# A change to a kernel

A Trainium2 kernel in Tile for eight cores. Each change is traced through the code before it is run; then its result is given, and at the end why.

## The inputs

From the reference program:

~~~python
D_MODEL = 1024
BATCH = 1
SEQ = 512
DEPTH = 1
HEAD_DIM = 128
DSA_HEADS = 4
MOBA_HEADS = 4
IDX_HEADS = 8
IDX_DIM = 64
DSA_TOPK_MAX = 256
MOBA_BLOCK = 256
MOBA_TOPK = 3
D_FF = -(-8 * D_MODEL // 768) * 256
ROPE_THETA = 10000.0
EPS = 1e-6
NEG = -1e30
DSA_Q_BLOCK = 128
MOBA_Q_BLOCK = 32
DSA_W = DSA_HEADS * HEAD_DIM
MOBA_W = MOBA_HEADS * HEAD_DIM
IN_SIZES = (DSA_W, DSA_W, DSA_W, IDX_HEADS * IDX_DIM, IDX_DIM, IDX_HEADS,
            MOBA_W, MOBA_W, MOBA_W, D_MODEL, D_MODEL)
IN_W = sum(IN_SIZES)
N_MOD = 6
kernel_name = "hybrid_dsa_moba_gated_block"
_drawn_inputs = setup_float32
def setup_float32(seed: int = 0) -> dict:
    key = jax.random.key(0)
    ks = jax.random.split(key, 16)
    f32 = jnp.float32
    def w(k, shape, fan_in):
        return jax.random.normal(k, shape, f32) * fan_in ** -0.5
    def gain(k, shape):
        return 1.0 + 0.02 * jax.random.normal(k, shape, f32)
    return {
        "x": jax.random.normal(ks[0], (BATCH, SEQ, D_MODEL), f32),
        "c": jax.random.normal(ks[1], (BATCH, D_MODEL), f32),
        "w_mod": w(ks[2], (DEPTH, D_MODEL, N_MOD * D_MODEL), D_MODEL),
        "b_mod": 0.02 * jax.random.normal(ks[3], (DEPTH, N_MOD * D_MODEL), f32),
        "g_mix_norm": gain(ks[4], (DEPTH, D_MODEL)),
        "g_ffn_norm": gain(ks[5], (DEPTH, D_MODEL)),
        "w_in": w(ks[6], (DEPTH, D_MODEL, IN_W), D_MODEL),
        "g_q_dsa": gain(ks[7], (DEPTH, HEAD_DIM)),
        "g_k_dsa": gain(ks[8], (DEPTH, HEAD_DIM)),
        "g_q_moba": gain(ks[9], (DEPTH, HEAD_DIM)),
        "g_k_moba": gain(ks[10], (DEPTH, HEAD_DIM)),
        "w_br_dsa": w(ks[11], (DEPTH, DSA_W, D_MODEL), DSA_W),
        "w_br_moba": w(ks[12], (DEPTH, MOBA_W, D_MODEL), MOBA_W),
        "w_out": w(ks[13], (DEPTH, D_MODEL, D_MODEL), D_MODEL),
        "w_gate_up": w(ks[14], (DEPTH, D_MODEL, 2 * D_FF), D_MODEL),
        "w_down": w(ks[15], (DEPTH, D_FF, D_MODEL), D_FF),
    }
def setup_float32(seed=0):
    import zlib
    import numpy as np
    out = dict(_drawn_inputs(seed))
    spreads = {}
    factors = {'g_mix_norm': 7.535,
     'g_ffn_norm': 4.032,
     'g_q_dsa': 8.0,
     'g_k_dsa': 8.0,
     'g_q_moba': 8.0,
     'g_k_moba': 8.0}
    for name, (base, spread) in spreads.items():
        noise = np.random.default_rng([zlib.crc32(name.encode()), seed]).standard_normal(out[name].shape)
        drawn = base * np.exp(spread * noise) if base else spread * noise
        out[name] = __import__('jax').numpy.asarray(drawn.astype(out[name].dtype))
    for name, factor in factors.items():
        out[name] = (out[name] * factor).astype(out[name].dtype)
    return out
def setup_inputs():
    return {k: jnp.asarray(v).astype(jnp.bfloat16) for k, v in setup_float32(0).items()}
~~~

## The kernel

This version passes the check below.

~~~python
import numpy as np
import ml_dtypes
import concourse.bass as bass
from concourse import mybir
BF = mybir.dt.bfloat16
F32 = mybir.dt.float32
ALU = mybir.AluOpType
AF = mybir.ActivationFunctionType
AX = mybir.AxisListType
RG = [list(range(8))]
NEG = -1e30
EPS = 1e-6
S, D = 512, 1024
def input_shard_spec():
    return {}
def _rope(dim):
    inv = np.float32(10000.0) ** (-np.arange(0, dim, 2, dtype=np.float32) / np.float32(dim))
    ang = np.arange(S, dtype=np.float32)[:, None] * inv[None, :].astype(np.float32)
    return np.cos(ang).astype(np.float32), np.sin(ang).astype(np.float32)
def _consts():
    ch, sh = _rope(128)
    ci, si = _rope(64)
    rope = np.stack([ch.reshape(4, 128, 64), sh.reshape(4, 128, 64)]).transpose(2, 1, 0, 3).astype(np.float32)
    ir = np.zeros((8, 128, 2, 64), np.float32)
    cm = np.zeros((8, 128, 256), np.float32)
    sel = np.zeros((8, 128, 4, 128), np.float32)
    fl = np.zeros((8, 128, 8), np.float32)
    f2 = np.zeros((8, 2, 128), np.float32)
    for r in range(8):
        rows = slice(64 * r, 64 * r + 64)
        for g in range(2):
            ir[r, 64 * g:64 * g + 64, 0] = np.concatenate([ci[rows], ci[rows]], 1)
            ir[r, 64 * g:64 * g + 64, 1] = np.concatenate([-si[rows], si[rows]], 1)
        for half in range(2):
            for i in range(64):
                q = 64 * r + i
                key = half * 256 + np.arange(256)
                cm[r, half * 64 + i] = np.where(key <= q, np.float32(-1e-30) * key, NEG)
        if r < 4:
            for half in range(2):
                for par in range(2):
                    for i in range(64):
                        sel[r, half * 64 + i, half * 2 + par, par * 64 + i] = 1.0
        f2[r, 0 if r < 4 else 1] = 1.0
        fl[r, :, r] = 1.0
    tri = np.where(np.arange(128)[None, :] <= np.arange(128)[:, None], 0.0, NEG)
    bf = ml_dtypes.bfloat16
    matb = np.stack([np.eye(128), tri], axis=1).astype(bf)
    return rope, ir, matb, cm, sel.astype(bf), fl, f2.astype(bf)
def kernel(tc, ins, outs):
    nc = tc.nc
    with tc.sbuf_pool(name="sb", bufs=1) as sb, tc.psum_pool(name="ps", bufs=1) as pp:
        _body(tc, nc, ins, outs[0], sb, pp)
def _body(tc, nc, ins, out, sb, pp):
    V, A, G, T, SY = nc.vector, nc.scalar, nc.gpsimd, nc.tensor, nc.sync
    rope_c, ir_c, matb_c, cm_c, sel_c, fl_c, f2_c = _consts()
    rope_d = nc.inline_tensor(rope_c, name="rope_tab")
    ir_d = nc.inline_tensor(ir_c, name="ir_tab")
    matb_d = nc.inline_tensor(matb_c, name="matb_tab")
    cm_d = nc.inline_tensor(cm_c, name="cm_tab")
    sel_d = nc.inline_tensor(sel_c, name="sel_tab")
    fl_d = nc.inline_tensor(fl_c, name="fl_tab")
    f2_d = nc.inline_tensor(f2_c, name="f2_tab")
    pid = nc.partition_id()
    TAGS = {"wgu": "widx", "wd": "wqkv", "m1": "hf", "m2": "rope", "x1a": "cg", "x1": "sg"}
    def st(shape, dt, name):
        return sb.tile(list(shape), dt, name=name, tag=TAGS.get(name, name))
    def rot(shape, dt, name, bufs):
        return sb.tile(list(shape), dt, name=name, tag=name, bufs=bufs)
    NB = {"q": 4, "l": 2, "c": 2}
    def ps(tag, dt=F32, n=512, name="ps"):
        return pp.tile([128, n], dt, name=name, tag=tag, bufs=NB[tag])
    w_in = ins["w_in"][0].rearrange("(k p) n -> p k n", p=128)
    w_mod = ins["w_mod"][0].rearrange("(k p) n -> p k n", p=128)
    w_gu = ins["w_gate_up"][0].rearrange("(k p) n -> p k n", p=128)
    mod1f = st([128, 8, 2], F32, "mod1f")
    mod2f = st([128, 8, 4], F32, "mod2f")
    Hh = st([128, 8, 8, 64], BF, "Hh")
    Hl = st([128, 8, 8, 64], BF, "Hl")
    kk = st([128, 8, 2, 64], BF, "kk")
    gr = st([128, 2, 8, 64], BF, "gr")
    ma = st([128, 8, 256], BF, "ma")
    orr = st([128, 8, 64], BF, "orr")
    H2 = st([128, 8, 8, 64], BF, "H2")
    X1 = st([128, 8, 64], F32, "X1")
    ar2 = st([128, 8, S], BF, "ar2")
    AR = [t[:].rearrange("p a b c -> p a (b c)") for t in (Hh, Hl)] + [ar2[:]]
    OUT = H2[:].rearrange("p a b c -> p (a b c)").rearrange("p (j r c) -> p j r c", j=4, r=8)
    recv = [mod1f, mod2f, Hh, Hl, kk, gr, ma, orr, H2, X1, ar2]
    small = st([24, 128], BF, "small")
    for i, nm in enumerate(("c", "g_mix_norm", "g_ffn_norm")):
        SY.dma_start(out=small[8 * i:8 * i + 8, :], in_=ins[nm][0].rearrange("(k p) -> k p", p=128))
    matb = st([128, 2, 128], BF, "matb")
    SY.dma_start(out=matb[:], in_=matb_d[:, :, :])
    xo = st([64, D], BF, "xo")
    A.dma_start(out=xo[:], in_=ins["x"][0][bass.ds(pid * 64, 64), :])
    gqk = st([2, 256], BF, "gqk")
    for i, nm in enumerate(("g_q_dsa", "g_q_moba", "g_k_dsa", "g_k_moba")):
        A.dma_start(out=gqk[i % 2:i % 2 + 1, 128 * (i // 2):128 * (i // 2) + 128], in_=ins[nm][:, :])
    f2 = st([2, 128], BF, "f2")
    A.dma_start(out=f2[:], in_=f2_d[bass.ds(pid, 1), :, :].rearrange("a p s -> p (a s)"))
    wm1 = st([128, 8, 256], BF, "wm1")
    SY.dma_start(out=wm1[:], in_=w_mod[:, :, bass.ds(pid * 256, 256)])
    bm = st([1, 768], BF, "bm")
    SY.dma_start(out=bm[:, 0:256], in_=ins["b_mod"][:, bass.ds(pid * 256, 256)])
    SY.dma_start(out=bm[:, 256:768], in_=ins["b_mod"][:, bass.ds(pid * 512 + 2048, 512)])
    ir = st([128, 2, 64], F32, "ir")
    SY.dma_start(out=ir[:], in_=ir_d[bass.ds(pid, 1), :, :, :].rearrange("a p s c -> p (a s) c"))
    widx = st([128, 8, 584], BF, "widx")
    SY.dma_start(out=widx[:], in_=w_in[:, :, 1536:2120])
    rope = st([128, 4, 2, 64], F32, "rope")
    SY.dma_start(out=rope[:], in_=rope_d[:, :, :, :])
    cm = st([128, 256], F32, "cm")
    SY.dma_start(out=cm[:], in_=cm_d[bass.ds(pid, 1), :, :].rearrange("a p s -> p (a s)"))
    hoff = pid * 128 + (pid // 4) * 1608
    wqkv = st([128, 8, 3, 128], BF, "wqkv")
    for i in range(3):
        SY.dma_start(out=wqkv[:, :, i, :], in_=w_in[:, :, bass.ds(hoff + 512 * i, 128)])
    sel = st([128, 4, 128], BF, "sel")
    SY.dma_start(out=sel[:], in_=sel_d[bass.ds(pid, 1), :, :, :].rearrange("a p s c -> p (a s) c"))
    fl = st([128, 8], F32, "fl")
    SY.dma_start(out=fl[:], in_=fl_d[bass.ds(pid, 1), :, :].rearrange("a p s -> p (a s)"))
    wg = st([128, 2, 8, 128], BF, "wg")
    wm2 = st([128, 8, 512], BF, "wm2")
    wbr = st([128, 8, D], BF, "wbr")
    wo = st([128, 8, D], BF, "wo")
    def gate(tiles, src):
        for t in tiles:
            A.copy(t, src)
    def load_mid():
        for i in range(2):
            SY.dma_start(out=wg[:, i, :, :], in_=w_in[:, :, bass.ds(pid * 128 + (3656 + 1024 * i), 128)])
        for i in range(2):
            SY.dma_start(out=wm2[:, 4 * i:4 * i + 4, :], in_=w_mod[:, 4 * i:4 * i + 4, bass.ds(pid * 512 + 2048, 512)])
        for i, nm in enumerate(("w_br_dsa", "w_br_moba")):
            v = ins[nm][0].rearrange("(k p) n -> p k n", p=128)
            for j in range(2):
                SY.dma_start(out=wbr[:, 4 * i + 2 * j:4 * i + 2 * j + 2, :], in_=v[:, 2 * j:2 * j + 2, :])
        v = ins["w_out"][0].rearrange("(k p) n -> p k n", p=128)
        for i in range(4):
            SY.dma_start(out=wo[:, 2 * i:2 * i + 2, :], in_=v[:, 2 * i:2 * i + 2, :])
    def load_late(wgu, wd):
        for i in range(2):
            SY.dma_start(out=wgu[:, i, :, :], in_=w_gu[:, :, bass.ds(pid * 352 + 2816 * i, 352)])
        wdv = ins["w_down"][0].rearrange("(r q) n -> q r n", q=352)
        for m in range(3):
            n = 128 if m < 2 else 96
            SY.dma_start(out=wd[0:n, m, :, :], in_=wdv[m * 128:m * 128 + n, :, bass.ds(pid * 128, 128)])
    I32 = mybir.dt.int32
    def rsqrt(dst, src, eps, tmp, iters=3):
        xe, t = tmp
        V.tensor_scalar(xe, src, eps, None, ALU.add)
        V.tensor_scalar(dst.bitcast(I32), xe.bitcast(I32), -0.5, float(0x5f3759df), ALU.mult, ALU.add)
        for _ in range(iters):
            V.tensor_tensor(t, dst, dst, ALU.mult)
            V.scalar_tensor_tensor(t, t, -0.5, xe, ALU.mult, ALU.mult)
            V.scalar_tensor_tensor(dst, t, 1.5, dst, ALU.add, ALU.mult)
    ident = matb[:, 0, :]
    oneb = st([128, 128], BF, "oneb")
    V.memset(oneb[:], 1.0)
    col = tc.collective(replica_groups=RG, shared_outs=[t[:] for t in recv], sems=14)
    with col as cc:
        sems = iter(cc.sems)
        def gather(dst, src, repeat=None, rearrange=None):
            s = next(sems)
            kw = dict(repeat=repeat) if repeat else dict(rearrange=rearrange)
            cc.remote_dma_broadcast_einops(dst, src, remote_sem=s, **kw)
            cc.wait_inc(s, 16, acquire=[dst])
        ss = st([64, 2], F32, "ss")
        scr = st([64, 512], BF, "scr")
        scr2 = st([64, 512], BF, "scr2")
        A.activation(scr[:], xo[:, 0:512], AF.Square, accum_out=ss[:, 0:1])
        V.scalar_tensor_tensor(scr2[:], xo[:, 512:1024], 1.0, xo[:, 512:1024], ALU.mult, ALU.mult, accum_out=ss[:, 1:2])
        ssum = st([64, 1], F32, "ssum")
        V.tensor_tensor(ssum[:], ss[:, 0:1], ss[:, 1:2], ALU.add)
        rstd = st([64, 1], F32, "rstd")
        rt = st([64, 2], F32, "rt")
        rsqrt(rstd[:], ssum[:], D * EPS, (rt[:, 0:1], rt[:, 1:2]))
        dgf = st([64, 64], F32, "dgf")
        dgh = st([64, 64], BF, "dgh")
        dgl = st([64, 64], BF, "dgl")
        V.tensor_scalar(dgf[:], ident[0:64, 0:64], rstd[:], float(D) ** 0.5, ALU.mult, ALU.mult)
        V.tensor_copy(dgh[:], dgf[:])
        V.tensor_tensor(dgl[:], dgf[:], dgh[:], ALU.subtract)
        px = ps("l", name="px")
        for k in range(8):
            T.matmul(px[:, 64 * k:64 * k + 64], xo[:, 128 * k:128 * k + 128], dgh[:], start=True, stop=False)
            T.matmul(px[:, 64 * k:64 * k + 64], xo[:, 128 * k:128 * k + 128], dgl[:], start=False, stop=True)
        pt = ps("c", BF, 32, "pt")
        T.transpose(pt[:, 0:24], small[:], ident[0:24, 0:24])
        sm = st([128, 24], F32, "sm")
        V.tensor_copy(sm[:], pt[:, 0:24])
        th = st([128, 8], F32, "th")
        A.activation(th[:], sm[:, 0:8], AF.Tanh, scale=0.5)
        V.tensor_scalar(th[:], th[:], 0.5, 0.5, ALU.mult, ALU.add)
        silu = st([128, 8], F32, "silu")
        V.tensor_tensor(silu[:], th[:], sm[:, 0:8], ALU.mult)
        shl = st([128, 8, 2], BF, "shl")
        V.tensor_copy(shl[:, :, 0], silu[:])
        V.tensor_tensor(shl[:, :, 1], silu[:], shl[:, :, 0], ALU.subtract)
        one0 = st([1, 2], BF, "one0")
        V.memset(one0[:, 0:1], 1.0)
        V.memset(one0[:, 1:2], 0.0)
        def modpart(w, nb, b0, full, name):
            pm = ps("c", F32, 2 * nb, "pm")
            for j in range(nb):
                for k in range(8):
                    T.matmul(pm[:, 2 * j:2 * j + 2], w[:, k, 128 * j:128 * j + 128], shl[:, k, :],
                             start=k == 0, stop=False)
                T.matmul(pm[:, 2 * j:2 * j + 2], bm[0:1, b0 + 128 * j:b0 + 128 * j + 128], one0[:],
                         start=False, stop=True)
            mine = st([128, nb], F32, name)
            V.reduce_sum(mine[:], pm[:].rearrange("p (j two) -> p j two", two=2), axis=AX.X)
            gather(full[:], mine[:], repeat="R p f -> S p R f")
            return full[:].rearrange("p r j -> p (r j)")
        mod1 = modpart(wm1, 2, 0, mod1f, "mod1m")
        am = st([128, 8], F32, "am")
        V.scalar_tensor_tensor(am[:], mod1[:, 8:16], 1.0, sm[:, 8:16], ALU.add, ALU.mult)
        hf = st([128, 8, 64], F32, "hf")
        hh = st([128, 8, 64], BF, "hh")
        hl = st([128, 8, 64], BF, "hl")
        for q in range(2):
            sl = slice(4 * q, 4 * q + 4)
            for k in range(4 * q, 4 * q + 4):
                V.tensor_scalar(hf[:, k, :], px[:, 64 * k:64 * k + 64], am[:, k:k + 1], mod1[:, k:k + 1], ALU.mult, ALU.add)
            A.copy(hh[:, sl, :], hf[:, sl, :])
        for q in range(2):
            sl = slice(4 * q, 4 * q + 4)
            V.tensor_tensor(hl[:, sl, :], hf[:, sl, :], hh[:, sl, :], ALU.subtract)
        gather(Hh[:], hh[:], repeat="R p c f -> S p R c f")
        pk = ps("c", F32, 72, "pk")
        for c, src in ((0, hh), (1, hl)):
            for k in range(8):
                for g in range(2):
                    T.matmul(pk[64 * g:64 * g + 64, :], src[:, k, :], widx[:, k, 512:584],
                             start=(c == 0 and k == 0), stop=(c == 1 and k == 7))
        pq = ps("l", F32, 256, "pq")
        for c, src in ((0, hh), (1, hl)):
            for k in range(8):
                for g in range(2):
                    T.matmul(pq[64 * g:64 * g + 64, :], src[:, k, :], widx[:, k, 256 * g:256 * g + 256],
                             start=(c == 0 and k == 0), stop=(c == 1 and k == 7))
        ka = st([64, 64], F32, "ka")
        kb = st([64, 64], F32, "kb")
        khl = st([64, 4, 64], BF, "khl")
        V.memset(khl[:, 3, :], 0.0)
        V.tensor_tensor(ka[:], pk[0:64, 0:64], ir[0:64, 0, :], ALU.mult)
        V.tensor_tensor(kb[:].rearrange("p (a f) -> p a f", a=2), pk[0:64, 0:64].rearrange("p (a f) -> p a f", a=2)[:, ::-1, :],
                        ir[0:64, 1, :].rearrange("p (a f) -> p a f", a=2), ALU.mult)
        V.tensor_tensor(ka[:], ka[:], kb[:], ALU.add)
        V.tensor_copy(khl[:, 0:2, :], ka[:].unsqueeze(1).to_broadcast([64, 2, 64]))
        V.tensor_tensor(khl[:, 2, :], ka[:], khl[:, 0, :], ALU.subtract)
        ptk = ps("c", BF, 128, "ptk")
        for i in range(2):
            T.transpose(ptk[:, 64 * i:64 * i + 64], khl[:, 2 * i:2 * i + 2, :].rearrange("p a f -> p (a f)"), ident[0:64, 0:64])
        kt = st([128, 2, 64], BF, "kt")
        V.tensor_copy(kt[:].rearrange("p a f -> p (a f)"), ptk[:])
        gather(kk[:], kt[:], repeat="R p c f -> S p R c f")
        gather(Hl[:], hl[:], repeat="R p c f -> S p R c f")
        wabs = st([128, 8], F32, "wabs")
        wsgn = st([128, 8], F32, "wsgn")
        A.activation(wabs[:], pk[:, 64:72], AF.Abs, scale=(8 ** -0.5) * (64 ** -0.5))
        A.activation(wsgn[:], pk[:, 64:72], AF.Sign)
        qa = st([128, 4, 64], F32, "qa")
        qb = st([128, 4, 64], F32, "qb")
        pq3 = pq[:].rearrange("p (h f) -> p h f", h=4)
        V.tensor_tensor(qa[:], pq3, ir[:, 0, :].unsqueeze(1).to_broadcast([128, 4, 64]), ALU.mult)
        for a in range(2):
            V.tensor_tensor(qb[:, :, 32 * a:32 * a + 32], pq3[:, :, 32 - 32 * a:64 - 32 * a],
                            ir[:, 1, 32 * a:32 * a + 32].unsqueeze(1).to_broadcast([128, 4, 32]), ALU.mult)
        V.tensor_tensor(qa[:], qa[:], qb[:], ALU.add)
        qhl = st([128, 4, 2, 64], BF, "qhl")
        A.copy(qhl[:, :, 0, :], qa[:])
        V.tensor_tensor(qhl[:, :, 1, :], qa[:], qhl[:, :, 0, :], ALU.subtract)
        ptq = ps("c", BF, 512, "ptq")
        for h in range(4):
            T.transpose(ptq[:, 128 * h:128 * h + 128], qhl[:, h, :, :].rearrange("p a f -> p (a f)"), ident)
        qT = st([128, 4, 128], BF, "qT")
        V.tensor_copy(qT[:, 0:2, :].rearrange("p a f -> p (a f)"), ptq[:, 0:256])
        A.copy(qT[:, 2:4, :].rearrange("p a f -> p (a f)"), ptq[:, 256:512])
        score = st([128, 256], F32, "score")
        prev = cm
        for hp in range(4):
            pl = ps("l", name="pl")
            for e in range(2):
                h = hp + 4 * e
                for c in range(2):
                    for half in range(2):
                        T.matmul(pl[64 * half:64 * half + 64, 256 * e:256 * e + 256], qT[:, hp, 64 * e:64 * e + 64],
                                 kk[:, 4 * half:4 * half + 4, c, :], start=c == 0, stop=c == 1)
            for e in range(2):
                h = hp + 4 * e
                rl = rot([128, 256], F32, "rl", 3)
                A.activation(rl[:], pl[:, 256 * e:256 * e + 256], AF.Relu, scale=wabs[:, h:h + 1])
                V.scalar_tensor_tensor(score[:], rl[:], wsgn[:, h:h + 1], prev[:], ALU.mult, ALU.add)
                prev = score
        so = st([128, 128], F32, "so")
        wk = st([128, 256], F32, "wk")
        src = score
        for r in range(16):
            V.max(so[:, 8 * r:8 * r + 8], src[:])
            if r < 15:
                V.match_replace(wk[:], so[:, 8 * r:8 * r + 8], src[:], -3e38)
            src = wk
        mg = st([64, 128], F32, "mg")
        V.tensor_tensor(mg[:], so[0:64, :], so[64:128, 127::-1], ALU.max)
        thr = st([128, 1], F32, "thr")
        V.tensor_reduce(thr[0:64, :], mg[:], axis=AX.X, op=ALU.min)
        V.tensor_copy(thr[64:128, :], thr[0:64, :])
        mk = st([128, 256], BF, "mk")
        V.tensor_scalar(mk[:], score[:], thr[:], NEG, ALU.is_lt, ALU.mult)
        pgb = ps("c", F32, 256, "pgb")
        T.matmul(pgb[:], f2[:], gqk[:], start=True, stop=True)
        gb = st([128, 2, 128], F32, "gb")
        A.copy(gb[:].rearrange("p a f -> p (a f)"), pgb[:])
        ng = st([128, 2, 64], F32, "ng")
        A.mul(ng[:], gb[:, :, 64:128], -1.0)
        cg = st([128, 4, 2, 128], F32, "cg")
        sg = st([128, 4, 2, 128], F32, "sg")
        for hf_ in range(2):
            o = slice(64 * hf_, 64 * hf_ + 64)
            gs_ = ng[:] if hf_ == 0 else gb[:, :, 0:64]
            for i in range(2):
                G.tensor_tensor(cg[:, :, i, o], rope[:, :, 0, :], gb[:, i, o].unsqueeze(1).to_broadcast([128, 4, 64]), ALU.mult)
                G.tensor_tensor(sg[:, :, i, o], rope[:, :, 1, :], gs_[:, i, :].unsqueeze(1).to_broadcast([128, 4, 64]), ALU.mult)
        gate([wg[0:1, 0, 0, 0:1]], Hl[0:1, 7, 0, 0:1])
        load_mid()
        pz = [ps("q", F32, 384, "pz") for _ in range(4)]
        for j in range(4):
            for k in range(8):
                for e in range(2):
                    T.matmul(pz[j][64 * e:64 * e + 64, 256:384], Hh[:, 2 * j + e, k, :], wqkv[:, k, 2, :], start=k == 0, stop=k == 7)
            for k in range(8):
                for e in range(2):
                    T.matmul(pz[j][64 * e:64 * e + 64, 0:256], Hh[:, 2 * j + e, k, :], wqkv[:, k, 0:2, :], start=k == 0, stop=False)
        vv = st([128, 4, 128], BF, "vv")
        sq = st([128, 4, 2], F32, "sq")
        pw = st([128, 4, 2], F32, "pw")
        qkT = st([128, 4, 4, 128], BF, "qkT")
        nscq = st([128, 4], F32, "nscq")
        for j in range(4):
            for k in range(8):
                for e in range(2):
                    T.matmul(pz[j][64 * e:64 * e + 64, 0:256], Hl[:, 2 * j + e, k, :], wqkv[:, k, 0:2, :], start=False, stop=k == 7)
            A.copy(vv[:, j, :], pz[j][:, 256:384])
            for i in range(2):
                sc_ = rot([128, 128], BF, "sc_", 2)
                A.activation(sc_[:], pz[j][:, 128 * i:128 * i + 128], AF.Square, accum_out=sq[:, j, i:i + 1])
            pt_ = rot([128, 4], F32, "pt_", 4)
            rsqrt(pw[:, j, :], sq[:, j, :], 128 * EPS, (pt_[:, 0:2], pt_[:, 2:4]))
            V.tensor_scalar(pw[:, j, 1:2], pw[:, j, 1:2], 128 ** 0.5, None, ALU.mult)
            xq = rot([128, 256], F32, "xq", 3)
            A.copy(xq[:, 0:128], pz[j][:, 0:128])
            A.activation(xq[:, 128:256], pz[j][:, 128:256], AF.Copy, scale=pw[:, j, 1:2])
            ta = rot([128, 256], F32, "ta", 3)
            tb = rot([128, 256], F32, "tb", 3)
            G.tensor_tensor(ta[:], xq[:], cg[:, j].rearrange("p a f -> p (a f)"), ALU.mult)
            x4 = xq[:].rearrange("p (i a f) -> p i a f", i=2, a=2)
            G.tensor_tensor(tb[:].rearrange("p (i a f) -> p i a f", i=2, a=2), x4[:, :, ::-1, :],
                            sg[:, j].rearrange("p i (a f) -> p i a f", a=2), ALU.mult)
            G.tensor_tensor(ta[:], ta[:], tb[:], ALU.add)
            qkh = rot([128, 2, 256], BF, "qkh", 2)
            A.copy(qkh[:, 0, :], ta[:])
            G.tensor_tensor(qkh[:, 1, :], ta[:], qkh[:, 0, :], ALU.subtract)
            ptz = ps("c", BF, 512, "ptz")
            for c in range(2):
                for i in range(2):
                    T.transpose(ptz[:, 256 * i + 128 * c:256 * i + 128 * c + 128], qkh[:, c, 128 * i:128 * i + 128], ident)
            A.copy(qkT[:, j].rearrange("p a f -> p (a f)"), ptz[:])
            V.tensor_scalar(nscq[:, j:j + 1], pw[:, j, 0:1], -1.0, None, ALU.mult)
        gs = st([128, 2, S], BF, "gs")
        for i in range(2):
            p = ps("l", name="pg_")
            for k in range(8):
                T.matmul(p[:].rearrange("p (r f) -> p r f", r=8), wg[:, i, k, :], Hh[:, :, k, :], start=k == 0, stop=k == 7)
            tg = rot([128, S], F32, "tg", 2)
            A.activation(tg[:], p[:], AF.Tanh, scale=0.5)
            G.tensor_scalar(gs[:, i, :], tg[:], 0.5, 0.5, ALU.mult, ALU.add)
        gather(gr[:], gs[:], rearrange="R p h (S f) -> S p h R f")
        mod2 = modpart(wm2, 4, 256, mod2f, "mod2m")
        pS = []
        for j in range(4):
            L = 128 * (j + 1)
            p = ps("q", name="pS")
            p3 = p[:, 0:L].rearrange("p (t f) -> p t f", f=128)
            T.matmul(p3, qkT[:, j, 0, :], qkT[:, 0:j + 1, 2, :], start=True, stop=False)
            T.matmul(p3, qkT[:, j, 0, :], qkT[:, 0:j + 1, 3, :], start=False, stop=False)
            T.matmul(p3, qkT[:, j, 1, :], qkT[:, 0:j + 1, 2, :], start=False, stop=False)
            T.matmul(p[:, 128 * j:L], ident, matb[:, 1, :], start=False, stop=j == 0)
            pS.append(p)
        pxo = ps("c", BF, 512, "pxo")
        for k in range(8):
            T.transpose(pxo[:, 64 * k:64 * k + 64], xo[:, 128 * k:128 * k + 128], ident[0:64, 0:64])
        xoT = st([128, 8, 64], F32, "xoT")
        A.copy(xoT[:], pxo[:].rearrange("p (k f) -> p k f", k=8))
        af = st([128, 8], F32, "af")
        V.scalar_tensor_tensor(af[:], mod2[:, 16:24], 1.0, sm[:, 16:24], ALU.add, ALU.mult)
        afr = st([128, 8], F32, "afr")
        V.tensor_scalar(afr[:], af[:], float(D) ** 0.5, None, ALU.mult)
        sf = st([128, 8, 2], BF, "sf")
        V.tensor_copy(sf[:, :, 0], mod2[:, 8:16])
        V.tensor_tensor(sf[:, :, 1], mod2[:, 8:16], sf[:, :, 0], ALU.subtract)
        gtf = st([128, 1], F32, "gtf")
        gt8 = st([128, 8], F32, "gt8")
        V.tensor_tensor(gt8[:], mod2[:, 24:32], fl[:], ALU.mult)
        V.reduce_sum(gtf[:], gt8[:], axis=AX.X)
        gather(ma[:], mk[:], repeat="R p f -> S p R f")
        wgu = st([128, 2, 8, 352], BF, "wgu")
        wd = st([128, 3, 8, 128], BF, "wd")
        gate([wgu[0:1, 0, 0, 0:1]], ma[0:1, 7, 0:1])
        load_late(wgu, wd)
        oT = st([128, S], BF, "oT")
        for j in range(4):
            L = 128 * (j + 1)
            p = pS[j]
            if j >= 1:
                mms = []
                for half in range(2 if j >= 2 else 1):
                    n = min(256, L - 256 * half)
                    for par in range(2):
                        mms.append((half, par, n))
                for a, (half, par, n) in enumerate(mms):
                    T.matmul(p[:, 256 * half:256 * half + n], sel[:, 2 * half + par, :], ma[:, 2 * j + par, 0:n],
                             start=False, stop=a == len(mms) - 1)
            mx = rot([128, 1], F32, "mx", 4)
            V.reduce_max(mx[:], p[:, 0:L], axis=AX.X)
            nb = rot([128, 1], F32, "nb", 4)
            V.tensor_tensor(nb[:], mx[:], nscq[:, j:j + 1], ALU.mult)
            pe = rot([128, S], BF, "pe", 4)
            smx = rot([128, 1], F32, "smx", 4)
            A.activation(pe[:, 0:L], p[:, 0:L], AF.Exp, scale=pw[:, j, 0:1], bias=nb[:], accum_out=smx[:])
            ri = rot([128, 1], F32, "ri", 4)
            V.reciprocal(ri[:], smx[:])
            V.tensor_scalar(pe[:, 0:L], pe[:, 0:L], ri[:], None, ALU.mult)
            ptp = ps("l", BF, 512, "ptp")
            for t in range(j + 1):
                T.transpose(ptp[:, 128 * t:128 * t + 128], pe[:, 128 * t:128 * t + 128], ident)
            pts = rot([128, S], BF, "pts", 4)
            V.tensor_copy(pts[:, 0:L], ptp[:, 0:L])
            po = ps("c", F32, 128, "po")
            for t in range(j + 1):
                T.matmul(po[:], vv[:, t, :], pts[:, 128 * t:128 * t + 128], start=t == 0, stop=t == j)
            A.copy(oT[:, 128 * j:128 * j + 128], po[:])
        gather(orr[:], oT[:], rearrange="R p (S f) -> S p R f")
        biasf = ps("c", F32, 12, "biasf")
        bff = st([128, 6], F32, "bff")
        hbf = st([128, 6], F32, "hbf")
        V.memset(bff[:], 0.0)
        for m in range(3):
            n = 128 if m < 2 else 96
            for g in range(2):
                c = 2 * (2 * m + g)
                for k in range(8):
                    T.matmul(biasf[0:n, c:c + 2], wgu[:, g, k, 128 * m:128 * m + n], sf[:, k, :], start=k == 0, stop=k == 7)
        b3 = biasf[:].rearrange("p (j two) -> p j two", two=2)
        V.reduce_sum(bff[:, 0:4], b3[:, 0:4, :], axis=AX.X)
        V.reduce_sum(bff[0:96, 4:6], b3[0:96, 4:6, :], axis=AX.X)
        V.tensor_scalar(hbf[:], bff[:], 0.5, None, ALU.mult)
        mgd = st([128, 8, 64], BF, "mgd")
        pA = ps("q", name="pA")
        pB = ps("q", name="pB")
        for br, p in ((0, pA), (1, pB)):
            for ct in range(8):
                for h in range(4):
                    T.matmul(p[:, 64 * ct:64 * ct + 64], wbr[:, 4 * br + h, 128 * ct:128 * ct + 128],
                             orr[:, 4 * br + h, :], start=h == 0, stop=h == 3)
        m1 = st([128, S], F32, "m1")
        m2 = st([128, S], F32, "m2")
        V.tensor_tensor(m1[:], pA[:], gr[:, 0].rearrange("p r f -> p (r f)"), ALU.mult)
        V.tensor_tensor(m2[:], pB[:], gr[:, 1].rearrange("p r f -> p (r f)"), ALU.mult)
        V.tensor_tensor(mgd[:].rearrange("p r f -> p (r f)"), m1[:], m2[:], ALU.add)
        pX = ps("q", name="pX")
        for ct in range(8):
            for k in range(8):
                T.matmul(pX[:, 64 * ct:64 * ct + 64], wo[:, k, 128 * ct:128 * ct + 128], mgd[:, k, :],
                         start=k == 0, stop=k == 7)
        x1 = st([128, 8, 64], F32, "x1")
        V.tensor_tensor(x1[:], pX[:].rearrange("p (k f) -> p k f", k=8),
                        mod2[:, 0:8].unsqueeze(2).to_broadcast([128, 8, 64]), ALU.mult)
        V.tensor_tensor(x1[:], x1[:], xoT[:], ALU.add)
        x1s = st([128, 8, 64], BF, "x1s")
        A.activation(x1s[:], x1[:], AF.Square)
        x1a = st([128, 8, 64], F32, "x1a")
        V.tensor_tensor(x1a[:], x1[:], afr[:].unsqueeze(2).to_broadcast([128, 8, 64]), ALU.mult)
        pn = ps("l", F32, 64, "pn")
        for k in range(8):
            T.matmul(pn[:], oneb[:], x1s[:, k, :], start=k == 0, stop=k == 7)
        r2 = st([128, 64], F32, "r2")
        rr = st([128, 2, 64], F32, "rr")
        rsqrt(r2[:], pn[:], D * EPS, (rr[:, 0, :], rr[:, 1, :]))
        h2 = st([128, 8, 64], BF, "h2")
        V.tensor_tensor(h2[:], x1a[:], r2[:].unsqueeze(1).to_broadcast([128, 8, 64]), ALU.mult)
        gather(H2[:], h2[:], repeat="R p c f -> S p R c f")
        for m in range(3):
            n = 128 if m < 2 else 96
            pg = []
            for g in range(2):
                p = ps("q", name="pg")
                for k in range(8):
                    T.matmul(p[0:n, :].rearrange("p (r f) -> p r f", r=8), wgu[:, g, k, 128 * m:128 * m + n], H2[:, :, k, :],
                             start=k == 0, stop=k == 7)
                pg.append(p)
            tt = rot([128, S], F32, "tt", 2)
            gg = rot([128, S], F32, "gg", 2)
            A.activation(tt[0:n, :], pg[0][0:n, :], AF.Tanh, scale=0.5, bias=hbf[0:n, 2 * m:2 * m + 1])
            A.activation(gg[0:n, :], pg[0][0:n, :], AF.Identity, scale=0.5, bias=hbf[0:n, 2 * m:2 * m + 1])
            V.scalar_tensor_tensor(gg[0:n, :], tt[0:n, :], 1.0, gg[0:n, :], ALU.add, ALU.mult)
            ac = st([128, S], BF, f"ac{m}")
            V.scalar_tensor_tensor(ac[0:n, :], pg[1][0:n, :], bff[0:n, 2 * m + 1:2 * m + 2], gg[0:n, :], ALU.add, ALU.mult)
            gather(AR[m][0:n], ac[0:n], repeat="R p f -> S p R f")
            if m == 0:
                gather(X1[:], x1[:], rearrange="R p S f -> S p R f")
        py = ps("l", name="py")
        for m in range(3):
            n = 128 if m < 2 else 96
            for r in range(8):
                T.matmul(py[:], wd[0:n, m, r, :], AR[m][0:n, r, :], start=(m == 0 and r == 0), stop=(m == 2 and r == 7))
        yo = st([128, S], BF, "yo")
        V.scalar_tensor_tensor(yo[:], py[:], gtf[:], X1[:].rearrange("p r f -> p (r f)"), ALU.mult, ALU.add)
        pyt = ps("c", BF, 512, "pyt")
        for j in range(4):
            T.transpose(pyt[:, 128 * j:128 * j + 128], yo[:, 128 * j:128 * j + 128], ident)
        yt = st([128, 4, 128], BF, "yt")
        V.tensor_copy(yt[:].rearrange("p j c -> p (j c)"), pyt[:])
        gather(OUT, yt[:], repeat="R p j c -> S p j R c")
    SY.dma_start(out=out[0].rearrange("(j p) d -> p j d", p=128), in_=OUT.rearrange("p j r c -> p j (r c)"))
~~~

## The check

Each version is built for the chip and then run in the instruction-level simulator with its race detector on. The run must end, and the outputs must be finite and agree with the reference within bounds. A version can fail by a data race, a semaphore race, a deadlock, NaN or inf, wrong values, a read of memory that it has not written, or a refusal by the build. The simulator fills memory that was never written with NaN and refuses most reads of bytes that still belong to an earlier tile. Tile gives a tile its slot at its first write; tiles of one tag take their slots in the order in which the code first writes them, while other ready work may be reordered; a deadlock over slots is found when the kernel is built. The race detector takes semaphore waits and drains, with what follows from them, as order. Queue order serves between TensorE's matmuls and transposes, except in the row-tile case below; on another engine it does not order a compute instruction's write after an earlier compute instruction's read, whatever the distance. It also counts as data races, when nothing orders them, two engines on one PSUM bank and 32-partition quadrant, reads included; two matmuls from different row tiles of one tiling mode into one bank and quadrant; and two Pool instructions in which different Q7 cores both read or both write the same 16 partitions, the cores being counted from each operand's start partition. A wait on an engine's compute instruction covers its earlier compute instructions. Most reads of SBUF or PSUM bytes last written under another tensor's name are refused, padding included.

## Change 1, to the kernel above

~~~diff
--- before.py
+++ after.py
@@ -88,60 +88,79 @@
     OUT = H2[:].rearrange("p a b c -> p (a b c)").rearrange("p (j r c) -> p j r c", j=4, r=8)
     recv = [mod1f, mod2f, Hh, Hl, kk, gr, ma, orr, H2, X1, ar2]
     small = st([24, 128], BF, "small")
-    for i, nm in enumerate(("c", "g_mix_norm", "g_ffn_norm")):
-        SY.dma_start(out=small[8 * i:8 * i + 8, :], in_=ins[nm][0].rearrange("(k p) -> k p", p=128))
-    matb = st([128, 2, 128], BF, "matb")
-    SY.dma_start(out=matb[:], in_=matb_d[:, :, :])
+    def ld_small(eng, i, nm):
+        eng.dma_start(out=small[8 * i:8 * i + 8, :], in_=ins[nm][0].rearrange("(k p) -> k p", p=128))
+    ld_small(SY, 0, "c")
+    wm1 = st([128, 8, 256], BF, "wm1")
+    SY.dma_start(out=wm1[:], in_=w_mod[:, :, bass.ds(pid * 256, 256)])
     xo = st([64, D], BF, "xo")
     A.dma_start(out=xo[:], in_=ins["x"][0][bass.ds(pid * 64, 64), :])
+    ld_small(A, 1, "g_mix_norm")
+    ld_small(A, 2, "g_ffn_norm")
+    bm = st([1, 768], BF, "bm")
+    A.dma_start(out=bm[:, 0:256], in_=ins["b_mod"][:, bass.ds(pid * 256, 256)])
+    ir = st([128, 2, 64], F32, "ir")
+    widx = st([128, 8, 584], BF, "widx")
+    SY.dma_start(out=widx[:, 0:4, :], in_=w_in[:, 0:4, 1536:2120])
+    SY.dma_start(out=ir[:], in_=ir_d[bass.ds(pid, 1), :, :, :].rearrange("a p s c -> p (a s) c"))
     gqk = st([2, 256], BF, "gqk")
     for i, nm in enumerate(("g_q_dsa", "g_q_moba", "g_k_dsa", "g_k_moba")):
         A.dma_start(out=gqk[i % 2:i % 2 + 1, 128 * (i // 2):128 * (i // 2) + 128], in_=ins[nm][:, :])
     f2 = st([2, 128], BF, "f2")
     A.dma_start(out=f2[:], in_=f2_d[bass.ds(pid, 1), :, :].rearrange("a p s -> p (a s)"))
-    wm1 = st([128, 8, 256], BF, "wm1")
-    SY.dma_start(out=wm1[:], in_=w_mod[:, :, bass.ds(pid * 256, 256)])
-    bm = st([1, 768], BF, "bm")
-    SY.dma_start(out=bm[:, 0:256], in_=ins["b_mod"][:, bass.ds(pid * 256, 256)])
-    SY.dma_start(out=bm[:, 256:768], in_=ins["b_mod"][:, bass.ds(pid * 512 + 2048, 512)])
-    ir = st([128, 2, 64], F32, "ir")
-    SY.dma_start(out=ir[:], in_=ir_d[bass.ds(pid, 1), :, :, :].rearrange("a p s c -> p (a s) c"))
-    widx = st([128, 8, 584], BF, "widx")
-    SY.dma_start(out=widx[:], in_=w_in[:, :, 1536:2120])
+    A.dma_start(out=bm[:, 256:768], in_=ins["b_mod"][:, bass.ds(pid * 512 + 2048, 512)])
+    def gate(dst, src):
+        A.activation(dst, src, AF.Copy, scale=0.0)
+    cm = st([128, 256], F32, "cm")
     rope = st([128, 4, 2, 64], F32, "rope")
-    SY.dma_start(out=rope[:], in_=rope_d[:, :, :, :])
-    cm = st([128, 256], F32, "cm")
+    matb = st([128, 2, 128], BF, "matb")
+    fl = st([128, 8], F32, "fl")
+    sel = st([128, 4, 128], BF, "sel")
+    gate(widx[0:1, 4, 0:1], wm1[0:1, 0, 0:1])
+    SY.dma_start(out=widx[:, 4:8, :], in_=w_in[:, 4:8, 1536:2120])
+    gate(cm[0:1, 0:1], wm1[0:1, 0, 0:1])
     SY.dma_start(out=cm[:], in_=cm_d[bass.ds(pid, 1), :, :].rearrange("a p s -> p (a s)"))
     hoff = pid * 128 + (pid // 4) * 1608
     wqkv = st([128, 8, 3, 128], BF, "wqkv")
-    for i in range(3):
-        SY.dma_start(out=wqkv[:, :, i, :], in_=w_in[:, :, bass.ds(hoff + 512 * i, 128)])
-    sel = st([128, 4, 128], BF, "sel")
-    SY.dma_start(out=sel[:], in_=sel_d[bass.ds(pid, 1), :, :, :].rearrange("a p s c -> p (a s) c"))
-    fl = st([128, 8], F32, "fl")
-    SY.dma_start(out=fl[:], in_=fl_d[bass.ds(pid, 1), :, :].rearrange("a p s -> p (a s)"))
     wg = st([128, 2, 8, 128], BF, "wg")
     wm2 = st([128, 8, 512], BF, "wm2")
     wbr = st([128, 8, D], BF, "wbr")
     wo = st([128, 8, D], BF, "wo")
-    def gate(tiles, src):
-        for t in tiles:
-            A.copy(t, src)
-    def load_mid():
+    def load_qkv(src):
+        gate(wqkv[0:1, 0, :, 0], src)
+        gate(rope[0:1, 0, 0, 0:1], src[:, 0:1])
+        SY.dma_start(out=rope[:], in_=rope_d[:, :, :, :])
+        for i in range(3):
+            SY.dma_start(out=wqkv[:, :, i, :], in_=w_in[:, :, bass.ds(hoff + 512 * i, 128)])
+    def load_mid(src):
+        gate(wg[0:1, :, 0, 0], src)
         for i in range(2):
             SY.dma_start(out=wg[:, i, :, :], in_=w_in[:, :, bass.ds(pid * 128 + (3656 + 1024 * i), 128)])
+        gate(wm2[0:1, 0::4, 0], src)
         for i in range(2):
             SY.dma_start(out=wm2[:, 4 * i:4 * i + 4, :], in_=w_mod[:, 4 * i:4 * i + 4, bass.ds(pid * 512 + 2048, 512)])
+        gate(sel[0:1, 0, 0:1], src[:, 0:1])
+        SY.dma_start(out=sel[:], in_=sel_d[bass.ds(pid, 1), :, :, :].rearrange("a p s c -> p (a s) c"))
+        gate(matb[0:1, 0, 0:1], src[:, 0:1])
+        SY.dma_start(out=matb[:], in_=matb_d[:, :, :])
+        gate(fl[0:1, 0:1], src[:, 0:1])
+        SY.dma_start(out=fl[:], in_=fl_d[bass.ds(pid, 1), :, :].rearrange("a p s -> p (a s)"))
+    def load_br(src):
+        gate(wbr[0:1, 0::2, 0], src)
         for i, nm in enumerate(("w_br_dsa", "w_br_moba")):
             v = ins[nm][0].rearrange("(k p) n -> p k n", p=128)
             for j in range(2):
                 SY.dma_start(out=wbr[:, 4 * i + 2 * j:4 * i + 2 * j + 2, :], in_=v[:, 2 * j:2 * j + 2, :])
+    def load_wo(src):
+        gate(wo[0:1, 0::2, 0], src)
         v = ins["w_out"][0].rearrange("(k p) n -> p k n", p=128)
         for i in range(4):
             SY.dma_start(out=wo[:, 2 * i:2 * i + 2, :], in_=v[:, 2 * i:2 * i + 2, :])
-    def load_late(wgu, wd):
+    def load_late(wgu, wd, src):
+        gate(wgu[0:1, :, 0, 0], src[:, 0:2])
         for i in range(2):
             SY.dma_start(out=wgu[:, i, :, :], in_=w_gu[:, :, bass.ds(pid * 352 + 2816 * i, 352)])
+        gate(wd[0:1, :, 0, 0], src[:, 0:3])
         wdv = ins["w_down"][0].rearrange("(r q) n -> q r n", q=352)
         for m in range(3):
             n = 128 if m < 2 else 96
@@ -155,9 +174,11 @@
             V.tensor_tensor(t, dst, dst, ALU.mult)
             V.scalar_tensor_tensor(t, t, -0.5, xe, ALU.mult, ALU.mult)
             V.scalar_tensor_tensor(dst, t, 1.5, dst, ALU.add, ALU.mult)
-    ident = matb[:, 0, :]
     oneb = st([128, 128], BF, "oneb")
     V.memset(oneb[:], 1.0)
+    idt = st([128, 128], BF, "idt")
+    G.affine_select(idt[:], oneb[:], pattern=[[-1, 128]], compare_op=ALU.is_equal, fill=0.0, base=0, channel_multiplier=1)
+    ident = idt[:]
     col = tc.collective(replica_groups=RG, shared_outs=[t[:] for t in recv], sems=14)
     with col as cc:
         sems = iter(cc.sems)
@@ -166,26 +187,6 @@
             kw = dict(repeat=repeat) if repeat else dict(rearrange=rearrange)
             cc.remote_dma_broadcast_einops(dst, src, remote_sem=s, **kw)
             cc.wait_inc(s, 16, acquire=[dst])
-        ss = st([64, 2], F32, "ss")
-        scr = st([64, 512], BF, "scr")
-        scr2 = st([64, 512], BF, "scr2")
-        A.activation(scr[:], xo[:, 0:512], AF.Square, accum_out=ss[:, 0:1])
-        V.scalar_tensor_tensor(scr2[:], xo[:, 512:1024], 1.0, xo[:, 512:1024], ALU.mult, ALU.mult, accum_out=ss[:, 1:2])
-        ssum = st([64, 1], F32, "ssum")
-        V.tensor_tensor(ssum[:], ss[:, 0:1], ss[:, 1:2], ALU.add)
-        rstd = st([64, 1], F32, "rstd")
-        rt = st([64, 2], F32, "rt")
-        rsqrt(rstd[:], ssum[:], D * EPS, (rt[:, 0:1], rt[:, 1:2]))
-        dgf = st([64, 64], F32, "dgf")
-        dgh = st([64, 64], BF, "dgh")
-        dgl = st([64, 64], BF, "dgl")
-        V.tensor_scalar(dgf[:], ident[0:64, 0:64], rstd[:], float(D) ** 0.5, ALU.mult, ALU.mult)
-        V.tensor_copy(dgh[:], dgf[:])
-        V.tensor_tensor(dgl[:], dgf[:], dgh[:], ALU.subtract)
-        px = ps("l", name="px")
-        for k in range(8):
-            T.matmul(px[:, 64 * k:64 * k + 64], xo[:, 128 * k:128 * k + 128], dgh[:], start=True, stop=False)
-            T.matmul(px[:, 64 * k:64 * k + 64], xo[:, 128 * k:128 * k + 128], dgl[:], start=False, stop=True)
         pt = ps("c", BF, 32, "pt")
         T.transpose(pt[:, 0:24], small[:], ident[0:24, 0:24])
         sm = st([128, 24], F32, "sm")
@@ -213,17 +214,40 @@
             V.reduce_sum(mine[:], pm[:].rearrange("p (j two) -> p j two", two=2), axis=AX.X)
             gather(full[:], mine[:], repeat="R p f -> S p R f")
             return full[:].rearrange("p r j -> p (r j)")
+        ss = st([64, 2], F32, "ss")
+        scr = st([64, 512], BF, "scr")
+        scr2 = st([64, 512], BF, "scr2")
+        A.activation(scr[:], xo[:, 0:512], AF.Square, accum_out=ss[:, 0:1])
+        V.scalar_tensor_tensor(scr2[:], xo[:, 512:1024], 1.0, xo[:, 512:1024], ALU.mult, ALU.mult, accum_out=ss[:, 1:2])
+        ssum = st([64, 1], F32, "ssum")
+        V.tensor_tensor(ssum[:], ss[:, 0:1], ss[:, 1:2], ALU.add)
+        rstd = st([64, 1], F32, "rstd")
+        rt = st([64, 2], F32, "rt")
+        rsqrt(rstd[:], ssum[:], D * EPS, (rt[:, 0:1], rt[:, 1:2]))
+        dgf = st([64, 64], F32, "dgf")
+        dgh = st([64, 64], BF, "dgh")
+        dgl = st([64, 64], BF, "dgl")
+        V.tensor_scalar(dgf[:], ident[0:64, 0:64], rstd[:], float(D) ** 0.5, ALU.mult, ALU.mult)
+        V.tensor_copy(dgh[:], dgf[:])
+        V.tensor_tensor(dgl[:], dgf[:], dgh[:], ALU.subtract)
+        px = ps("l", name="px")
+        for k in range(8):
+            T.matmul(px[:, 64 * k:64 * k + 64], xo[:, 128 * k:128 * k + 128], dgh[:], start=True, stop=False)
+            T.matmul(px[:, 64 * k:64 * k + 64], xo[:, 128 * k:128 * k + 128], dgl[:], start=False, stop=True)
+        xs = st([128, 512], F32, "xs")
+        A.copy(xs[:], px[:])
         mod1 = modpart(wm1, 2, 0, mod1f, "mod1m")
         am = st([128, 8], F32, "am")
         V.scalar_tensor_tensor(am[:], mod1[:, 8:16], 1.0, sm[:, 8:16], ALU.add, ALU.mult)
         hf = st([128, 8, 64], F32, "hf")
         hh = st([128, 8, 64], BF, "hh")
         hl = st([128, 8, 64], BF, "hl")
-        for q in range(2):
-            sl = slice(4 * q, 4 * q + 4)
-            for k in range(4 * q, 4 * q + 4):
-                V.tensor_scalar(hf[:, k, :], px[:, 64 * k:64 * k + 64], am[:, k:k + 1], mod1[:, k:k + 1], ALU.mult, ALU.add)
-            A.copy(hh[:, sl, :], hf[:, sl, :])
+        for k in (0, 1, 2, 3, 4):
+            V.tensor_scalar(hf[:, k, :], xs[:, 64 * k:64 * k + 64], am[:, k:k + 1], mod1[:, k:k + 1], ALU.mult, ALU.add)
+        for k in (5, 6, 7):
+            A.activation(hf[:, k, :], xs[:, 64 * k:64 * k + 64], AF.Identity, scale=am[:, k:k + 1], bias=mod1[:, k:k + 1])
+        V.tensor_copy(hh[:, 0:4, :], hf[:, 0:4, :])
+        A.copy(hh[:, 4:8, :], hf[:, 4:8, :])
         for q in range(2):
             sl = slice(4 * q, 4 * q + 4)
             V.tensor_tensor(hl[:, sl, :], hf[:, sl, :], hh[:, sl, :], ALU.subtract)
@@ -256,7 +280,10 @@
         kt = st([128, 2, 64], BF, "kt")
         V.tensor_copy(kt[:].rearrange("p a f -> p (a f)"), ptk[:])
         gather(kk[:], kt[:], repeat="R p c f -> S p R c f")
+        load_qkv(kt[0:1, 0, 0:3])
+        load_mid(kk[0:1, 7, 0, 0:2])
         gather(Hl[:], hl[:], repeat="R p c f -> S p R c f")
+        load_br(Hl[0:1, 7, 7, 0:4])
         wabs = st([128, 8], F32, "wabs")
         wsgn = st([128, 8], F32, "wsgn")
         A.activation(wabs[:], pk[:, 64:72], AF.Abs, scale=(8 ** -0.5) * (64 ** -0.5))
@@ -323,31 +350,27 @@
             for i in range(2):
                 G.tensor_tensor(cg[:, :, i, o], rope[:, :, 0, :], gb[:, i, o].unsqueeze(1).to_broadcast([128, 4, 64]), ALU.mult)
                 G.tensor_tensor(sg[:, :, i, o], rope[:, :, 1, :], gs_[:, i, :].unsqueeze(1).to_broadcast([128, 4, 64]), ALU.mult)
-        gate([wg[0:1, 0, 0, 0:1]], Hl[0:1, 7, 0, 0:1])
-        load_mid()
         pz = [ps("q", F32, 384, "pz") for _ in range(4)]
-        for j in range(4):
-            for k in range(8):
-                for e in range(2):
-                    T.matmul(pz[j][64 * e:64 * e + 64, 256:384], Hh[:, 2 * j + e, k, :], wqkv[:, k, 2, :], start=k == 0, stop=k == 7)
-            for k in range(8):
-                for e in range(2):
-                    T.matmul(pz[j][64 * e:64 * e + 64, 0:256], Hh[:, 2 * j + e, k, :], wqkv[:, k, 0:2, :], start=k == 0, stop=False)
         vv = st([128, 4, 128], BF, "vv")
         sq = st([128, 4, 2], F32, "sq")
         pw = st([128, 4, 2], F32, "pw")
         qkT = st([128, 4, 4, 128], BF, "qkT")
         nscq = st([128, 4], F32, "nscq")
         for j in range(4):
+            for c, H in ((0, Hh), (1, Hl)):
+                for k in range(8):
+                    for e in range(2):
+                        T.matmul(pz[j][64 * e:64 * e + 64, 0:256], H[:, 2 * j + e, k, :], wqkv[:, k, 0:2, :],
+                                 start=(c == 0 and k == 0), stop=(c == 1 and k == 7))
             for k in range(8):
                 for e in range(2):
-                    T.matmul(pz[j][64 * e:64 * e + 64, 0:256], Hl[:, 2 * j + e, k, :], wqkv[:, k, 0:2, :], start=False, stop=k == 7)
+                    T.matmul(pz[j][64 * e:64 * e + 64, 256:384], Hh[:, 2 * j + e, k, :], wqkv[:, k, 2, :], start=k == 0, stop=k == 7)
             A.copy(vv[:, j, :], pz[j][:, 256:384])
             for i in range(2):
                 sc_ = rot([128, 128], BF, "sc_", 2)
                 A.activation(sc_[:], pz[j][:, 128 * i:128 * i + 128], AF.Square, accum_out=sq[:, j, i:i + 1])
             pt_ = rot([128, 4], F32, "pt_", 4)
-            rsqrt(pw[:, j, :], sq[:, j, :], 128 * EPS, (pt_[:, 0:2], pt_[:, 2:4]))
+            rsqrt(pw[:, j, :], sq[:, j, :], 128 * EPS, (pt_[:, 0:2], pt_[:, 2:4]), 2)
             V.tensor_scalar(pw[:, j, 1:2], pw[:, j, 1:2], 128 ** 0.5, None, ALU.mult)
             xq = rot([128, 256], F32, "xq", 3)
             A.copy(xq[:, 0:128], pz[j][:, 0:128])
@@ -405,10 +428,7 @@
         V.tensor_tensor(gt8[:], mod2[:, 24:32], fl[:], ALU.mult)
         V.reduce_sum(gtf[:], gt8[:], axis=AX.X)
         gather(ma[:], mk[:], repeat="R p f -> S p R f")
-        wgu = st([128, 2, 8, 352], BF, "wgu")
-        wd = st([128, 3, 8, 128], BF, "wd")
-        gate([wgu[0:1, 0, 0, 0:1]], ma[0:1, 7, 0:1])
-        load_late(wgu, wd)
+        load_wo(mk[0:1, 0:4])
         oT = st([128, S], BF, "oT")
         for j in range(4):
             L = 128 * (j + 1)
@@ -442,6 +462,9 @@
                 T.matmul(po[:], vv[:, t, :], pts[:, 128 * t:128 * t + 128], start=t == 0, stop=t == j)
             A.copy(oT[:, 128 * j:128 * j + 128], po[:])
         gather(orr[:], oT[:], rearrange="R p (S f) -> S p R f")
+        wgu = st([128, 2, 8, 352], BF, "wgu")
+        wd = st([128, 3, 8, 128], BF, "wd")
+        load_late(wgu, wd, oT[0:1, 448:452])
         biasf = ps("c", F32, 12, "biasf")
         bff = st([128, 6], F32, "bff")
         hbf = st([128, 6], F32, "hbf")
@@ -487,7 +510,7 @@
             T.matmul(pn[:], oneb[:], x1s[:, k, :], start=k == 0, stop=k == 7)
         r2 = st([128, 64], F32, "r2")
         rr = st([128, 2, 64], F32, "rr")
-        rsqrt(r2[:], pn[:], D * EPS, (rr[:, 0, :], rr[:, 1, :]))
+        rsqrt(r2[:], pn[:], D * EPS, (rr[:, 0, :], rr[:, 1, :]), 2)
         h2 = st([128, 8, 64], BF, "h2")
         V.tensor_tensor(h2[:], x1a[:], r2[:].unsqueeze(1).to_broadcast([128, 8, 64]), ALU.mult)
         gather(H2[:], h2[:], repeat="R p c f -> S p R c f")
~~~

### Trace

1. The hunks, in the diff's order.
   - Preamble: `small`, `bm`, `widx`, `ir` and `gqk` loads are re-split between the SY and A queues. `widx` arrives in halves 0:4 and 4:8. `rope`, `wqkv`, `sel`, `fl` and `matb` loads move into helpers. `gate` becomes `A.activation(dst, src, AF.Copy, scale=0.0)`.
   - `ident` becomes `idt`, built by `G.affine_select` from `oneb`.
   - The `ss`/`px` block moves below `modpart`, and `xs` (F32, [128,512]) copies `px`.
   - `hf` is split: k=0..4 on V, k=5..7 on A. `hh` is split V/A.
   - `load_qkv`, `load_mid` and `load_br` come after the `kk` and `Hl` gathers, `load_wo` after `ma`, `load_late` after `orr`.
   - The `pz` loop does the q/k group first (Hh then Hl), then v, per j.
   - Two `rsqrt` calls get `iters` 2.

2. Gate shapes.
   - `wqkv[0:1, 0, :, 0]` is [1,3] and `kt[0:1, 0, 0:3]` is [1,3].
   - `wg[0:1, :, 0, 0]` is [1,2]; `wm2[0:1, 0::4, 0]` takes indices 0 and 4, also [1,2]; `kk[0:1, 7, 0, 0:2]` is [1,2].
   - `wbr` and `wo` with `0::2` take 0,2,4,6, so [1,4], against `Hl[0:1, 7, 7, 0:4]` and `mk[0:1, 0:4]`.
   - `wgu[0:1, :, 0, 0]` is [1,2] and `wd[0:1, :, 0, 0]` is [1,3], from `oT[0:1, 448:452]` cut to 2 and 3.
   - The others are [1,1].
   All are SBUF at partition 0, so ScalarE may read and write them.

3. Does each gate touch every load it is meant to hold, and does the DMA overwrite the gate's zero? `wbr` loads cover 0:2, 2:4, 4:6, 6:8, each with one gated element; `wo` likewise; `wm2` has 0:4 and 4:8; `wd` has m=0,1,2, with partition 0 inside every `0:n`. Each is a write-after-write on one tile in program order, which Tile orders. The DMA comes second, so real weights remain.

4. Can a gate carry NaN? The product is zero times the source, so only an unwritten, NaN or infinite source matters. `wm1` is fully loaded by its DMA; `kt` is written whole by `V.tensor_copy(kt...)`; `kk` and `Hl` have `wait_inc(..., acquire=[dst])` ahead; `mk` holds 0 or -1e30, finite in bf16; `oT` columns 448:452 are written by the j=3 `A.copy`. No NaN enters, and the bytes are overwritten anyway.

5. Is every moved load still ahead of its reader?
   - `rope` is filled in `load_qkv`; its first reader is the `cg` product, later in the text.
   - `wqkv` comes before `pz`, `wg` before `gs`, `wm2` before `mod2`.
   - `matb[:, 1, :]` is read in the `pS` loop, after `load_mid`. `matb[:, 0, :]` no longer has readers, since `ident` is `idt`.
   - `fl` is read by `gt8` and `sel` in the attention loop, both later.
   - `wbr`, `wo`, `wgu` and `wd` are read after their loads.
   - `bm[:, 0:256]` and `bm[:, 256:768]` are both loaded.
   No reader lacks a writer.

6. Is `idt` an identity? The index value is 0 + 1·p − j; where it equals 0 the input 1.0 is kept, otherwise fill 0.0. At p=0, j=0: 1; p=0, j=1: −1, so 0; p=127, j=127: 1. `oneb` is memset on V first, and G waits for it through Tile. Both operands are SBUF starting at partition 0, so each Q7 core keeps its own 16 partitions. The Trainium skill does not say whether this instruction takes `is_equal`; nothing printed refuses it.

7. PSUM in the new `pz` order. For j=0 the q/k group opens at c=0, k=0 with start in columns 0:256, separately for e=0 (partitions 0–63) and e=1 (64–127), and closes at c=1, k=7. Only then does v start in columns 256:384 of the same bank. The PSUM page of the Trainium skill says a starting matmul clears bits over the whole bank in its quadrants, but not data. Does that hurt q/k? The group has already taken its last addition, so its sums stay. j=1..3 use their own "q" slots, four in all. `A.copy(vv...)` and the Square follow on one tile, whose bank accesses Tile serializes. Sound.

8. `px` with "l" and `pt` with "c" swap places, but the order inside each tag is the same: "c" runs pt, pm, pk, ptk; "l" runs px, pq. In `px`, each 64-column group is opened and closed before the next. `xs` takes all 512 columns, all written. Moving the V reads to `xs` releases `px` earlier, so no slot cycle arises.

9. The `hf` split. V writes k=0..4, A writes 5..7 with `scale=am`, `bias=mod1`, both [128,1] F32. `hh[:, 4:8]` on A reads `hf` k=4 from V and 5..7 from A; the first is a Tile cross-engine wait. `hl` on V reads all of it. One fused rounding replaces two roundings, about 1e-7 relative, below the hi/lo split's own error.

10. Two Newton steps. The start is off by about 3.4%; one step gives about 1.8e-3, two about 5e-6. The logits here can reach a few hundred, so an error near 1e-3 to 2e-3 in an exponent. `nscq` derives from the same `pw`, so the maximum still cancels. The indexer threshold does not use these values, and `rstd` keeps three steps. Harmless.

11. Deadlock. ACT is in-order, so the gate on `kk` holds it until all cores send `kt`. Does any send need ACT work behind that gate? `kt` is made before it. The `Hl` gate needs `hl` from every core, and `hl` needs only `hf` and `hh`, also earlier. No core's `kk` or `Hl` send needs `wabs`. On SY the held DMAs wait for these gates. `mk` and `oT` are local. Slot reuse: `wgu` is first written by a gate after the last `widx` read (`pq`); `wd` after the last `wqkv` read (`pz`). Neither earlier tile depends on its successor. No cycle.

12. Remote overwrites. `AR[1]` is `Hl`, which peers overwrite with `ac1`. The new read of `Hl` is the `load_br` gate on ACT. A peer sends `ac` only after it has this core's `h2`, which needs `pn`, which needs ACT's `x1s`. Does that cover the gate? `x1s` needs `pX` and `pA`, and `pA` reads `wbr`, whose DMA waits for that very gate. So the order follows from data, not just from the queue. `kk` is never overwritten.

13. Semaphores: gathers are mod1, Hh, kk, Hl, gr, mod2, ma, orr, H2, three ac, X1, OUT, which is 14, equal to `sems=14` and unchanged. Space grows by 2048 bytes (`xs`) and 256 (`idt`) a partition. The sum of all the tiles is about 202,000 bytes before this, against about 212,992 usable, so about 8 KB stays free.

14. Weighing. No certain fault was found. The riskiest new access is the ACT read of `Hl`, closed by the chain through `wbr[:, 4 * br + h, ...]` to `h2`. What remains is the legality of `affine_select` with `is_equal`, and the small `rsqrt` loss. The forecast is a pass.

Verdict before the run: it passes the check (chance of passing: 86 in 100).

### Result

The version passed the check.

## Why change 1 passed

A near version read memory that it had not written, or went out of bounds:

~~~text
concourse.bass_interp.WorkerFailure: Worker process crashed during simulation: 2 (exit code 1), 3 (exit code 1), 4 (exit code 1), 5 (exit code 1), 6 (exit code 1), 7 (exit code 1), 8 (exit code 1)
Worker 2 raised RuntimeError: Attempt to read data for sbuf tensor Hl_110 (id: 9) accessed memory that's uninitialized
(The other workers' errors are in this exception's `raised`, and on stderr.)
~~~

From that version to this one:

~~~diff
--- before.py
+++ after.py
@@ -283,6 +283,6 @@
         load_qkv(kt[0:1, 0, 0:3])
         load_mid(kk[0:1, 7, 0, 0:2])
+        gather(Hl[:], hl[:], repeat="R p c f -> S p R c f")
         load_br(Hl[0:1, 7, 7, 0:4])
-        gather(Hl[:], hl[:], repeat="R p c f -> S p R c f")
         wabs = st([128, 8], F32, "wabs")
         wsgn = st([128, 8], F32, "wsgn")
~~~

The place that could most easily have broken is the gate that now reads a gathered buffer as a timing source: `load_br(Hl[0:1, 7, 7, 0:4])`, which runs `gate(wbr[0:1, 0::2, 0], src)` on ScalarE. The `scale=0.0` does not make the read harmless, because ScalarE still fetches those bytes of `Hl`, and only the broadcast from the cores fills them.

The line that keeps it right is `gather(Hl[:], hl[:], ...)` directly above. It announces the count with `cc.wait_inc(s, 16, acquire=[dst])`. That call executes nothing and holds no engine; it makes this core's later reads and writes of `Hl` wait for the count.

The near version had the same two lines reversed. The gate preceded the announcement, so nothing bound it to the arrival. The message names `sbuf tensor Hl_110` as uninitialized in the worker named in full; the gate is the reader, since in that version it is the only read of `Hl` ahead of the announcement, and the matmuls that read `Hl` come after it in both versions.

The rule comes from the settled meaning of `wait_inc` together with the code. `load_mid(kk[0:1, 7, 0, 0:2])` keeps the same order, after the `kk` gather, while the `mk`, `oT` and `kt` sources are written locally. How a chip would treat the reversed order is not run.

The trace in hindsight. The forecast was right. Step 4 decided it: "`kk` and `Hl` have `wait_inc(..., acquire=[dst])` ahead". Step 12 then covered the later overwrite of `Hl` by `ac1`, through `wbr`, `pA` and `h2`.

Step 1 is false where it says the "`widx`, `ir` and `gqk` loads are re-split between the SY and A queues": `widx` and `ir` stay on SY, and `gqk` stays on A. It is also loose on the helpers: `load_qkv` and `load_mid` stand after the `kk` gather but before the `Hl` gather, and only `load_br` follows both. Nothing rested on either. The 14 gathers, the 2048 and 256 added bytes and the gate shapes recount correctly.

Step 6 left the legality of `is_equal` in `affine_select` to a guess, and step 10 estimated the loss from two `rsqrt` iterations. The pass settles both for this check.

To carry over. When a change adds a read of a gathered buffer only to time a load, check that the read stands after the `wait_inc` that names that buffer in `acquire=`, since that declaration binds later accesses only.
